# A change to a kernel

A Trainium2 kernel in raw Bass. Each change is traced through the code before it is run; then its result is given, and at the end why.

## The inputs

From the reference program:

~~~python
D_MODEL = 2048
BATCH = 1
SEQ = 256
DEPTH = 1
DEC_BATCH = 8
DEC_SEQ = 1
PAST_LEN = 2048
PAGE_SIZE = 128
S5_WIDTH = D_MODEL // 2
S5_GROUP = 16
S5_GROUPS = S5_WIDTH // S5_GROUP
S5_STATE = 64
HG_WIDTH = D_MODEL // 2
HG_HEAD_DIM = 128
HG_HEADS = HG_WIDTH // HG_HEAD_DIM
HG_CHUNK = 64
SPLIT_SIZES = (S5_WIDTH, HG_WIDTH, HG_WIDTH, HG_WIDTH, HG_WIDTH, D_MODEL, D_MODEL)
IN_COLS = sum(SPLIT_SIZES)
SPLIT_POINTS = tuple(np.cumsum(SPLIT_SIZES)[:-1].tolist())
N_GROUPS = 4
EXPERTS_PER_GROUP = 8
N_EXPERTS = N_GROUPS * EXPERTS_PER_GROUP
TOP_K = 2
D_EXPERT = 256
PLE_DIM = 256
DEEPNORM_ALPHA = (2 * DEPTH) ** 0.25
DEEPNORM_BETA = (8 * DEPTH) ** -0.25
LN_EPS = 1e-5
RMS_EPS = 1e-6
DT_MIN = 1e-3
DT_MAX = 1e-1
kernel_name = "s5_hgrn2_gated_parallel_hiermoe_decoder_step"
F32 = jnp.float32
~~~

The reference program's inputs, by name, type and shape:

~~~text
x_prompt: float32 [1, 256, 2048]
x_sample: float32 [8, 1, 2048]
p_prompt: float32 [1, 1, 256, 256]
p_sample: float32 [1, 8, 1, 256]
state_s5_re: float32 [1, 8, 64, 64]
state_s5_im: float32 [1, 8, 64, 64]
state_hgrn: float32 [1, 8, 8, 128, 128]
w_in: float32 [1, 2048, 9216]
s5_lambda_re: float32 [1, 64, 64]
s5_lambda_im: float32 [1, 64, 64]
s5_log_dt: float32 [1, 64]
s5_b_re: float32 [1, 64, 64, 16]
s5_b_im: float32 [1, 64, 64, 16]
s5_c_re: float32 [1, 64, 16, 64]
s5_c_im: float32 [1, 64, 16, 64]
s5_d: float32 [1, 1024]
s5_w_glu: float32 [1, 1024, 1024]
hg_lower_bounds: float32 [1, 1024]
hg_norm_gain: float32 [1, 128]
w_branch_a: float32 [1, 1024, 2048]
w_branch_b: float32 [1, 1024, 2048]
w_out: float32 [1, 2048, 2048]
ln1_gain: float32 [1, 2048]
ln1_bias: float32 [1, 2048]
w_group_router: float32 [1, 2048, 4]
b_group_router: float32 [1, 4]
w_expert_router: float32 [1, 2048, 32]
b_expert_router: float32 [1, 32]
w_exp_gate: float32 [1, 32, 2048, 256]
w_exp_up: float32 [1, 32, 2048, 256]
w_exp_down: float32 [1, 32, 256, 2048]
w_ple_proj: float32 [1, 256, 2048]
w_ple_gate: float32 [1, 2048, 2048]
ln2_gain: float32 [1, 2048]
ln2_bias: float32 [1, 2048]
~~~

## The kernel

This version passes the check below. Parts that the changes do not touch are left out, as marked.

~~~python
from contextlib import ExitStack
import numpy as np
import concourse.bass as bass
from concourse import mybir
F32 = mybir.dt.float32
F32R = mybir.dt.float32r
I32 = mybir.dt.int32
U32 = mybir.dt.uint32
ALU = mybir.AluOpType
ACT = mybir.ActivationFunctionType
AX_X = mybir.AxisListType.X
P = 128
D = 2048
KD = D // P
T = 256
NB = 8
NT = T + NB
HALF = 128
W = 1024
KW = W // P
NST = 32
HEADS = 8
HG = 4
GROUPS, EPG, FE = 4, 8, 256
NEXP = GROUPS * EPG
RM = 10
FILLERS = (40, 12)
FIXED = 8
WIDE = 12
PAIRS = [[2 * g, 2 * g + 1] for g in range(NEXP // 2)]
# ... lines 31 to 40 stand in the diff
NORM_ORDER = (2, 0, 1)
LEVELS = [1, 2, 4, 8, 16, 32, 64]
C_ID, C_LT, C_IO, C_MJ, C_MC, C_MB, C_CS = 0, 128, 256, 384, 388, 390, 392
C_RS = 408
C_MASK = C_RS + 512
C_END = C_MASK + 8 * 128
def shape_constants():
    r = np.arange(128)
    c = np.zeros((128, C_END), np.float32)
    c[:, C_ID:C_ID + 128] = np.eye(128)
    c[:, C_LT:C_LT + 128] = r[:, None] < r[None, :]
    c[:, C_IO:C_IO + 128] = r[None, :]
    c[:, C_MJ:C_MJ + 4] = (r[:, None] // 32) == np.arange(4)
    c[:, C_MC:C_MC + 2] = ((r[:, None] // 16) % 2) == np.arange(2)
    c[:, C_MB:C_MB + 2] = (r[:, None] // 64) == np.arange(2)
    for h in range(HG):
        c[:, C_CS + h * HG + h] = 1.0 / 128
        c[h, C_RS + h * 128:C_RS + (h + 1) * 128] = 1.0
    c[:, C_MASK:C_MASK + 128] = np.eye(128)
    for n, w in enumerate(LEVELS):
        s, t = r[:, None], r[None, :]
        c[:, C_MASK + (n + 1) * 128:C_MASK + (n + 2) * 128] = (
            (s // (2 * w) == t // (2 * w)) & (s // w % 2 == 0) & (t // w % 2 == 1))
    return c
RD = 4
RH = 2
BLK_IN, BLK_GLU, BLK_BB, BLK_BA, BLK_O, BLK_END = 0, 18, 20, 24, 28, 32
N_IN, N_GLU, N_BB, N_BA, N_O, N_END = 0, 72, 76, 84, 92, 108
SPLIT_IN = 8
def is_split(n):
# ... lines 71 to 73 left out
def build(nc, t, outs):
    base = (nc.sbuf_base + 63) // 64 * 64
    end = nc.sbuf_usable_end
    R_CONST = base
# ... lines 78 to 81 left out
    R_RAW = R_GAB + 2 * KD * NT * 4
    R_HI = R_RAW + RD * 8192
    R_AR = R_HI + RH * 8192
    assert R_AR + 59520 <= end
    used_const = [R_CONST]
    def at(name, off, shape, dt=F32):
        return nc.alloc_sbuf_tensor_at(name, shape, dt, offset=off)
    def const(name, shape, dt=F32):
        size = 4
        for s in shape[1:]:
            size *= s
        off = used_const[0]
        used_const[0] = off + (size + 31) // 32 * 32
        assert used_const[0] <= R_XT, name
        return at(name, off, shape, dt)
    ident = const("ident", [P, 128])
    lowtri = const("lowtri", [P, 128])
    iota = const("iota", [P, 128])
    ones = const("ones", [P, 128])
    small = const("small", [P, 24])
    maskJ, maskC, maskB = small[:, 0:4], small[:, 4:6], small[:, 6:8]
    colsel = small[:, 8:24].rearrange("p (h m) -> p h m", h=HG)
    rowsel_at = used_const[0]
    rowsel = const("rowsel", [HG, HG, 128])
    masks_at = used_const[0]
    masks = const("masks", [P, 8, 128])
    dskip = const("dskip", [P, KW])
    gnorm = const("gnorm", [P, 1])
    lbraw = const("lbraw", [P, KW])
    lb = const("lb", [P, KW])
# ... lines 112 to 118 stand in the diff
    ab = const("ab", [P, 2, NST])
    mag = const("mag", [P, NST])
    stats = const("stats", [P, 3, 4, 6])
    mv = const("mv", [P, 3, 2])
    rstd = const("rstd", [P, 3])
    nmr = const("nmr", [P, 3])
    XT = at("XT", R_XT, [P, KD, NT])
    U = at("U", R_Z, [P, KW, NT])
    Q = at("Q", R_Z + ZSZ, [P, KW, NT])
    FG = at("FG", R_Z + 2 * ZSZ, [P, KW, NT])
    IV = at("IV", R_Z + 3 * ZSZ, [P, KW, NT])
    G = at("G", R_Z + 4 * ZSZ, [P, KW, NT])
    GA = at("GA", R_GAB, [P, KD, NT])
    GB = at("GB", R_GAB + KD * NT * 4, [P, KD, NT])
    XH = at("XH", R_GAB, [P, KD, NT], F32R)
    XL = at("XL", R_GAB + KD * NT * 4, [P, KD, NT], F32R)
    raw = at("raw", R_RAW, [P, RD, 2048])
    lo = at("lo", R_RAW, [P, RD, 2048], F32R)
    hi = at("hi", R_HI, [P, RH, 2048], F32R)
    xtok = at("xtok", R_AR, [P, 3, D])
    Pr = at("Pr", R_AR, [P, NST, HALF])
    Pi = at("Pi", R_AR + 16384, [P, NST, HALF])
    BBT = at("BBT", R_AR + 32768, [P, 2, KW, 128])
    CT = at("CT", R_AR + 40960, [P, 2, KW, 128])
    wA = at("wA", R_AR + 49152, [P, 2, T])
    wB = at("wB", R_AR + 51200, [P, 2, T])
    ws = at("ws", R_AR + 53248, [P, 2, T])
    xst = at("xst", R_AR + 55296, [P, 2, 2, T])
    o = R_Z + 3 * ZSZ
    braw = at("braw", o, [P, 2, NST, 16])
# ... lines 149 to 184 left out
    YGL = at("YGL", R_AR + ZSZ, [P, KW, NT], F32R)
    YAH = at("YAH", R_AR + 2 * ZSZ, [P, KW, NT], F32R)
    YAL = at("YAL", R_AR + 3 * ZSZ, [P, KW, NT], F32R)
    YBH = at("YBH", R_AR + 4 * ZSZ, [P, KW, NT], F32R)
    YBL = at("YBL", R_AR + 5 * ZSZ, [P, KW, NT], F32R)
    MH = at("MH", R_Z + ZSZ, [P, KD, NT], F32R)
    ML = at("ML", R_Z + 3 * ZSZ, [P, KD, NT], F32R)
    htok = at("htok", R_AR, [P, 3, D])
    wrr = at("wrr", R_AR + 40960, [P, KD, 36])
    rbias = at("rbias", R_AR + 47104, [P, 36])
    pT = at("pT", R_AR + 50272, [P, 2, NT])
    ptok = at("ptok", R_AR + 52416, [P, 3, 256])
    HT = at("HT", R_XT, [P, KD, NT])
    plebuf = at("plebuf", sigtmp_at, [P, 4, NT])
    atok = at("atok", R_Z, [P, 3, D])
    hH = at("hH", R_AR + 24576, [P, 2, KD, 128], F32R)
    hL = at("hL", R_AR, [P, 2, KD, 128], F32R)
    hS = at("hS", R_AR + 52384, [P, KD, 128], F32R)
    assert R_AR + 52384 + 8192 <= end
    selm = at("selm", R_AR + 40960, [P, 2, 2, 256], F32R)
    sels = at("sels", R_AR + 45056, [P, 2, 256], F32R)
    SelT = at("SelT", R_AR + 47104, [P, 2, NT], F32R)
    outh = at("outh", R_AR + 16384, [P, 2, 512], F32R)
    outl = at("outl", R_AR + 20480, [P, 2, 512], F32R)
    Xg = at("Xg", R_Z + 24576, [P, KD, 256])
    mslot = [at(f"mslot{n}", off, [P, 2048]) for n, off in enumerate(
        [R_GAB + 8192 * q for q in range(4)] + [R_RAW + 8192 * q for q in range(4)] + [R_HI, R_HI + 8192])]
    gsil = at("gsil", masks_at, [P, FE])
    hid = at("hid", masks_at + 1024, [P, FE])
    hidT = at("hidT", masks_at + 2048, [P, 2, 128])
# ... lines 215 to 220 stand in the diff
    lnrow = at("lnrow", R_AR + 45568, [KD, 2, 128])
    wsum = at("wsum", R_AR + 46720, [P, 2, 36])
    wall = at("wall", R_AR + 47264, [P, 2, 36])
    diag = at("diag", sigtmp_at, [P, 2, NT])
    spread_ln = at("spread_ln", R_AR + 16384, [P, 2, NT])
    small_at = [rowsel_at]
    def router_small(name, shape, dt=F32):
        size = 4
        for x in shape[1:]:
            size *= x
        off = small_at[0]
        small_at[0] = off + (size + 31) // 32 * 32
        assert small_at[0] <= rowsel_at + 2048, name
        return at(name, off, shape, dt)
    logit = router_small("logit", [P, 3, 36])
    lg8 = router_small("lg8", [P, 3, 8])
    gmx = router_small("gmx", [P, 3, 8])
    gix = router_small("gix", [P, 3, 8], U32)
    gif = router_small("gif", [P, 3, 8])
    ing = router_small("ing", [P, 3, 8])
    emx = router_small("emx", [P, 3, 8])
    eix = router_small("eix", [P, 3, 8], U32)
    eif = router_small("eif", [P, 3, 8])
    gex = router_small("gex", [P, 3, 4])
    rsm = router_small("rsm", [P, 3, 8])
    ctmp = router_small("ctmp", [P, 3, 8])
    mem8 = router_small("mem8", [P, 2, 3, EPG])
    o = R_Z
    beats = at("beats", o, [P, NEXP - FIXED, NEXP - FIXED])
    key = at("key", o + 3200, [P, NEXP])
    place = at("place", o + 3328, [P, NEXP])
    whose = at("whose", o + 3456, [P, NEXP])
    total = at("total", o + 3584, [P, NEXP])
    choice = at("choice", o + 3712, [P, 2, 3, NEXP])
    spot = at("spot", o + 4480, [P, 2, 3, NEXP])
    spotid = at("spotid", o + 5248, [P, 2, 3])
    memn = at("memn", o + 5312, [P, 3, NEXP])
    over = at("over", o + 5696, [P, 6])
    inall = at("inall", o + 5728, [P, 3, NEXP])
    ln1 = const("ln1", [P, 2, KD])
    lnk = const("lnk", [P, 2, KD])
    warm = const("warm", [P, 1])
    oh = const("oh", [P, 3, GROUPS])
    mem = const("mem", [P, 3, NEXP])
    comb = const("comb", [P, 3, NEXP])
    rank = const("rank", [P, 3, NEXP])
    flagf = const("flagf", [P, 2])
    flag = const("flag", [P, 1], I32)
    order = const("order", [P, NEXP], I32)
    with ExitStack() as ctx:
        def sem(name):
            return ctx.enter_context(nc.semaphore(name))
        bank = [ctx.enter_context(nc.psum_tensor(f"bank{n}", [P, 512], F32)) for n in range(8)]
        s_const, s_id, s_vec = sem("const_loaded"), sem("identity_loaded"), sem("vectors_loaded")
# ... lines 275 to 280 stand in the diff
        acc_ready = sem("tile_summed")
        acc_read = [sem(f"bank{m}_read") for m in range(4)]
        sig_ready = sem("sigmoid_ready")
        misc_ready = sem("side_bank_ready")
        misc_read = {b: sem(f"side_bank{b}_read") for b in (4, 5, 6, 7)}
        chain = sem("vector_chain")
        xh_done, xt_done = sem("x_high_done"), sem("x_split_done")
        a_hi, a_lo, a_raw = sem("act_high"), sem("act_low"), sem("act_raw")
        s_ones = sem("ones_set")
        lb_diff, lb_exp = sem("lower_bound_diff"), sem("lower_bound_exp")
        dt_exp, dt_wide = sem("dt_exp"), sem("dt_wide")
        ang_ready, trig_done, abs_done = sem("angle_ready"), sem("trig_done"), sem("abs_done")
        tab_part, tab_done = sem("table_products"), sem("table_sums")
        blk_ready, ublk_ready = sem("block_forms_ready"), sem("sample_u_ready")
        bu_ready, bu_read = sem("bu_ready"), sem("bu_read")
        xt_ready, xt_used = sem("s5_x_ready"), sem("s5_x_used")
        yt_ready, gelu_done = sem("y_ready"), sem("gelu_done")
        outT, st_out = sem("states_transposed"), sem("stores_done")
        h_k, h_q, h_sc, h_scread = sem("hg_k_ready"), sem("hg_level_ready"), sem("hg_scores"), sem("hg_scores_read")
        h_kts, h_blk, h_new = sem("hg_k_decayed"), sem("hg_v_spread"), sem("hg_state_new")
        h_stq = [sem("hg_state_in0"), sem("hg_state_in1")]
        h_sto = [sem("hg_state_out0"), sem("hg_state_out1")]
        h_ms, h_sqrt, h_rstd = sem("hg_ms"), sem("hg_sqrt"), sem("hg_rstd")
        h_fin, h_done = sem("hg_final"), sem("hg_done")
        hpre, stat_done = sem("h_pre_ready"), sem("stats_taken")
        ln_var, ln_sq, ln_nmr = sem("variance"), sem("deviation"), sem("ln_scalars")
        gained = sem("gained")
        norm_act = sem("normalized")
        w_gained, diag_ready = sem("router_weights_scaled"), sem("diagonals_ready")
        ht_mul, ht_done = sem("features_normalized"), sem("features_ready")
# ... lines 311 to 352 left out
        misc = {}
# ... lines 354 to 356 left out
        def block_of(rnd, g):
            for blk, groups in enumerate(BLOCKS[rnd]):
                if g in groups:
                    return blk, groups.index(g), g == groups[-1]
# ... lines 361 to 378 left out
        for rnd, plan in enumerate(PLANS):
            for g, experts in enumerate(plan):
                for s in range(4):
# ... lines 382 to 384 left out
                    if rnd == 0 and g in PLE_AT:
                        ple_places(PLE_AT[g], PLE_SLICE.get(s, ()))
# ... lines 387 to 402 left out
        def side_read(eng, name):
            n, b, use = misc[name]
# ... lines 405 to 416 left out
        def _(pe):
            ring = [4, 5, 6, 7]
            def side(name):
# ... lines 420 to 422 left out
                misc[name] = (len(misc), b, uses[b])
# ... lines 424 to 428 left out
            def mm(out, w, x, start, stop):
                return nc.tensor.matmul(out, w, x, start=start, stop=stop)
# ... lines 431 to 435 left out
            for k in range(KD):
# ... lines 437 to 439 left out
                for tt, (t0, tn) in enumerate(TOK):
                    last = nc.tensor.transpose(b[:, t0:t0 + tn], xtok[0:tn, tt, k * 128:(k + 1) * 128],
                                               ident[0:tn, 0:tn])
# ... lines 443 to 486 left out
            def hgrn(hg, p):
                H0 = hg * HG
                if p == 0:
                    for c in range(2):
                        b = side(("v", hg, c))
                        for hh in range(HG):
                            last = nc.tensor.transpose(b[:, hh * 128:(hh + 1) * 128],
                                                       IV[:, H0 + hh, c * 128:(c + 1) * 128], ident[:, :])
                        last.then_inc(misc_ready, 1)
                    pe.wait_ge(h_k, hg + 1)
                    for name, src, h0 in (("sv", IV, H0), ("sk", kk, 0)):
                        b = side((name, hg))
                        for hh in range(HG):
                            last = nc.tensor.transpose(b[0:NB, hh * 128:(hh + 1) * 128],
                                                       src[:, h0 + hh, T:NT], ident[:, :])
# ... lines 502 to 518 left out
                if p == 8:
                    pe.wait_ge(h_kts, hg + 1)
                    for c in range(2):
                        b = side(("k", hg, c))
                        for hh in range(HG):
                            last = nc.tensor.transpose(b[:, hh * 128:(hh + 1) * 128],
                                                       kt[:, 0, hh, c * 128:(c + 1) * 128], ident[:, :])
# ... lines 526 to 570 left out
            for c in range(N_GLU):
                if c == 1:
                    pe.wait_ge(dt_wide, 1)
                    b = side("par")
                    for i in range(3):
                        last = nc.tensor.transpose(b[:, 32 * i:32 * i + 32], parnat[:, i, :],
                                                   ident[0:32, 0:32])
                    last.then_inc(misc_ready, 1)
                if c == 5 or c == 6:
                    pe.wait_ge(blk_ready, c - 4)
                    for ri in range(2):
                        for half in range(2):
                            b = side((c, ri, half))
                            for q in range(4):
                                k = half * 4 + q
                                last = nc.tensor.transpose(
                                    b[:, q * 128:(q + 1) * 128],
                                    yblk[:, ri].rearrange("p t c -> p (t c)")[:, k * 128:(k + 1) * 128],
                                    ident[:, :])
                            last.then_inc(misc_ready, 1)
                if c == 7:
                    b = side("s")
                    for q in range(4):
                        last = nc.tensor.transpose(b[:, q * 128:(q + 1) * 128], snat[:, q // 2, q % 2, :],
                                                   ident[:, :])
# ... lines 596 to 619 left out
                if c == S5_END:
# ... lines 621 to 624 left out
                    for ri in range(2):
                        last = nc.tensor.transpose(b[0:NST, ri * 128:(ri + 1) * 128], fin[:, ri, :],
                                                   ident[:, :])
                    last.then_inc(misc_ready, 1)
                    b = side("xso")
                    for q in range(4):
                        last = nc.tensor.transpose(b[:, q * 128:(q + 1) * 128],
                                                   xs[:, q // 2, (q % 2) * 128:(q % 2 + 1) * 128], ident[:, :])
# ... lines 633 to 665 left out
            for k in range(2):
                for tt, (t0, tn) in enumerate(TOK):
                    last = nc.tensor.transpose(b2[k][:, t0:t0 + tn], ptok[0:tn, tt, k * 128:(k + 1) * 128],
                                               ident[0:tn, 0:tn])
# ... lines 670 to 672 left out
            for i in range(2):
                last = nc.tensor.transpose(b[:, i * KD:(i + 1) * KD], lnrow[:, i, :], ident[0:KD, 0:KD])
# ... lines 675 to 685 left out
            def to_tokens(name, src, ready):
                def go(j):
                    pe.wait_ge(ready, j + 1)
                    for tt, (t0, tn) in enumerate(TOK):
                        b = side((name, j, tt))
                        for q in range(4):
                            last = nc.tensor.transpose(b[0:tn, q * 128:(q + 1) * 128],
                                                       src[:, 4 * j + q, t0:t0 + tn], ident[:, :])
# ... lines 694 to 697 left out
            def logits_by_token():
                b = side("log")
                pe.wait_ge(logT_read, 1)
                for tt, (t0, tn) in enumerate(TOK):
                    last = nc.tensor.transpose(b[0:tn, tt * 36:(tt + 1) * 36], logT[:, t0:t0 + tn],
                                               ident[0:36, 0:36])
# ... lines 704 to 764 left out
            def ple_tokens(cb):
                pe.wait_ge(ple_mul, 4 * cb + 4)
                for tt, (t0, tn) in enumerate(TOK):
                    b = side(("ple", cb, tt))
                    for q in range(4):
                        last = nc.tensor.transpose(b[0:tn, q * 128:(q + 1) * 128], plebuf[:, q, t0:t0 + tn],
                                                   ident[:, :])
# ... lines 772 to 778 left out
            def rest(j):
                for tt, (t0, tn) in enumerate(TOK):
                    b = side(("rest", j, tt))
                    for q in range(4):
                        last = nc.tensor.transpose(b[0:tn, q * 128:(q + 1) * 128], HT[:, 4 * j + q, t0:t0 + tn],
                                                   ident[:, :])
                    last.then_inc(misc_ready, 1)
            def slots(rnd, g):
# ... lines 787 to 792 left out
                for tt, (t0, tn) in enumerate(TOK):
                    last = nc.tensor.transpose(b[:, t0:t0 + tn], sel[tt], ident[0:tn, 0:tn])
# ... lines 795 to 899 left out
            def turn(rnd, g):
                b = side(("hid", rnd, g))
                pe.wait_ge(hid_done, first_group[rnd] + g + 1)
                for j in range(2):
                    last = nc.tensor.transpose(b[:, j * 128:(j + 1) * 128], hid[:, j * 128:(j + 1) * 128],
                                               ident[:, :])
                last.then_inc(misc_ready, 1)
            def expert_round(rnd):
                groups = len(PLANS[rnd])
# ... lines 909 to 913 left out
                for g in range(groups):
                    nxt = next_block(rnd, g)
                    def between(s):
                        if g >= 2 and s < 2:
                            scatter(rnd, g - 2, 2 * s)
                            scatter(rnd, g - 2, 2 * s + 1)
                        if (rnd, g) == (0, REST_AT):
                            rest(s)
                        if (rnd, g, s) == (0, 0, 1):
                            counts()
                        if nxt is not None:
                            gather(rnd, nxt, 2 * s)
                            gather(rnd, nxt, 2 * s + 1)
                        if s == 2:
                            slots(rnd, g)
                        if (rnd, g, s) == (0, 0, 2):
                            spread_scalars()
                        if (rnd, g, s) == (0, groups - 1, 3):
                            norm_rows(0)
                        if rnd == 0 and g in PLE_AT:
                            for kq in PLE_SLICE.get(s, ()):
                                ple_gate(PLE_AT[g], kq)
                            if s == 3:
                                ple_projection(PLE_AT[g])
                    gate_up(rnd, g, between)
                    if g:
                        down(rnd, g - 1)
                    if rnd == 0 and g in PLE_AT:
                        ple_tokens(PLE_AT[g])
                    turn(rnd, g)
                for nb in range(4):
# ... lines 945 to 956 stand in the diff
            more = pe.value_load(flag[0:1, 0:1], min_val=0, max_val=1)
            with pe.If(more > 0):
                for rnd in range(1, len(PLANS)):
                    expert_round(rnd)
                norm_rows(1)
        @block.sync
        def _(sp):
            cc = t["consts"]
            def small_inputs():
                with nc.allow_non_contiguous_dma(reason="three short vectors, a feature on each partition"):
                    sp.dma_start(dskip[:, :], t["s5_d"][0].rearrange("(k p) -> p k", p=P)).then_inc(s_vec, 16)
                    sp.dma_start(lbraw[:, :], t["hg_lower_bounds"][0].rearrange("(k p) -> p k", p=P)).then_inc(
                        s_vec, 16)
                    sp.dma_start(gnorm[:, :], t["hg_norm_gain"][0].rearrange("(k p) -> p k", p=P)).then_inc(s_vec, 16)
                for i, n in enumerate(("s5_b_re", "s5_b_im")):
                    sp.dma_start(braw[:, i], t[n][0].rearrange("(t g) n c -> (g n) t c", g=2)).then_inc(s_bc, 16)
                for i, n in enumerate(("s5_c_re", "s5_c_im")):
                    sp.dma_start(craw[:, i], t[n][0].rearrange("(k g) c n -> (g c) k n", g=8)).then_inc(s_bc, 16)
                for i, n in enumerate(("state_s5_re", "state_s5_im")):
                    sp.dma_start(snat[:, i], t[n][0].rearrange("(r b) (t g) n -> (b t) r (g n)", r=2, g=2)).then_inc(
                        s_bc, 16)
                sp.dma_start(lowtri[:, :], cc[:, C_LT:C_LT + 128]).then_inc(s_const, 16)
                sp.dma_start(iota[:, :], cc[:, C_IO:C_IO + 128]).then_inc(s_const, 16)
                sp.dma_start(small[:, :], cc[:, C_MJ:C_MJ + 24]).then_inc(s_const, 16)
                sp.dma_start(rowsel[:, :, :], cc[0:HG, C_RS:C_RS + 512].rearrange("p (h n) -> p h n", h=HG)).then_inc(
                    s_const, 16)
                sp.dma_start(masks[:, :, :], cc[:, C_MASK:C_END].rearrange("p (h n) -> p h n", h=8)).then_inc(
                    s_const, 16)
            sp.dma_start(ident[:, :], cc[:, C_ID:C_ID + 128]).then_inc(s_id, 16)
            for i in range(2):
# ... lines 987 to 1024 left out
            def expert_round(rnd):
# ... lines 1026 to 1048 left out
                for g in range(len(plan)):
# ... lines 1050 to 1053 left out
                    for s in range(4):
                        gate_up_load(g, s)
                        if rnd == 0 and g in PLE_AT:
                            ple_load(PLE_AT[g], PLE_SLICE.get(s, ()))
# ... lines 1058 to 1079 left out
        def _(pool):
            def state_view(x, h):
                return x[0, :, h].rearrange("b k v -> k b v")
            for k in range(KD):
                side_read(pool, ("x", k))
                nc.gpsimd.tensor_tensor(XL[:, k, :], XT[:, k, :], XH[:, k, :].bitcast(F32),
                                        ALU.subtract).then_inc(xt_done, 1)
            pool.wait_ge(trig_done, 3)
            for n, w in enumerate(LEVELS[:-1]):
                cr = Pr[:, :, w - 1:w].to_broadcast([P, NST, w])
                ci = Pi[:, :, w - 1:w].to_broadcast([P, NST, w])
                for i, (dst, x, y, op) in enumerate(((Pr, cr, ci, ALU.subtract), (Pi, ci, cr, ALU.add))):
# ... lines 1092 to 1109 left out
            for h in range(HEADS):
# ... lines 1111 to 1113 left out
                if h + 2 < HEADS:
                    pool.wait_ge(misc_ready, misc[("o", hg, hh)][0] + 1)
# ... lines 1116 to 1137 left out
            for i, n in enumerate(("ln2_gain", "ln2_bias")):
                pool.dma_start(ln2row[8 * i:8 * i + 8, :], t[n][0].rearrange("(r n) -> r n", r=8)).then_inc(ln2_ld, 16)
# ... lines 1140 to 1150 left out
        def _(act):
            def side(name):
                n, b, use = misc[name]
                act.wait_ge(misc_ready, n + 1)
                return bank[b], misc_read[b]
            for k in range(KD):
                b, read = side(("x", k))
                nc.scalar.activation(XH[:, k, :], b[:, 0:NT], ACT.Copy).then_inc(xh_done, 1)
                if k == 7:
                    act.wait_ge(landed[0], 16)
                    nc.scalar.activation(hi[:, 0, :], raw[:, 0, :], ACT.Copy).then_inc(hi_done, 1)
            act.wait_ge(s_par, 48)
            nc.scalar.activation(dtn[:, :], dtn[:, :], ACT.Exp).then_inc(dt_exp, 1)
            def high(n):
# ... lines 1165 to 1169 left out
                nc.scalar.activation(hi[:, s % RH, :], raw[:, n % RD, :], ACT.Copy).then_inc(hi_done, 1)
            def hgrn(hg, p):
                if p == 0:
                    for n, name in enumerate((("v", hg, 0), ("v", hg, 1), ("sv", hg), ("sk", hg))):
                        b, read = side(name)
                        if n < 2:
                            nc.scalar.activation(vtok[:, n].rearrange("p h v -> p (h v)"), b[:, :],
                                                 ACT.Copy).then_inc(read, 1)
                        else:
                            nc.scalar.activation((svtok, sktok)[n - 2][:, :], b[0:NB, :], ACT.Copy).then_inc(
                                read, 1)
                if p == 8:
                    for c in range(2):
                        b, read = side(("k", hg, c))
                        nc.scalar.activation(ktok[:, c].rearrange("p h v -> p (h v)"), b[:, :],
                                             ACT.Copy).then_inc(read, 1)
                if p == 9:
                    b, read = side(("S", hg, 0))
                    nc.scalar.activation(S0[:, :, :].rearrange("p h v -> p (h v)"), b[:, :],
                                         ACT.Copy).then_inc(read, 1)
                if 11 <= p <= 14:
                    hh = p - 11
                    b, read = side(("o", hg, hh))
                    nc.scalar.activation(O4[:, hh, :], b[:, 0:NT], ACT.Copy)
# ... lines 1194 to 1197 left out
            for c in range(N_GLU):
# ... lines 1199 to 1211 left out
                if c == 5 or c == 6:
                    for ri in range(2):
                        for half in range(2):
                            b, read = side((c, ri, half))
                            dst = (BBT, CT)[c - 5][:, ri, half * 4:half * 4 + 4, :].rearrange("p k n -> p (k n)")
                            nc.scalar.activation(dst, b[:, :], ACT.Copy,
                                                 scale=-1.0 if c == 6 and ri else 1.0).then_inc(read, 1)
                if c == 7:
                    b, read = side("s")
                    nc.scalar.activation(sT[:, :, :].rearrange("p r n -> p (r n)"), b[:, :], ACT.Copy).then_inc(
# ... lines 1222 to 1227 left out
                if c % 4 == 3:
                    for m in range(4):
# ... lines 1230 to 1244 left out
                        nc.scalar.activation(dst, src, ACT.Copy if z in (0, 3) else ACT.Sigmoid).then_inc(
                            acc_read[m], 1)
            def bulk(xh, xraw, ready):
                act.wait_ge(*ready)
                nc.scalar.activation(xh, xraw, ACT.Copy).then_inc(a_hi, 1)
# ... lines 1250 to 1255 left out
            for n in range(N_GLU, N_END):
# ... lines 1257 to 1272 left out
                if n == N_O:
                    for k in range(2):
                        b, read = side(f"p{k}")
                        nc.scalar.activation(pT[:, k, :], b[:, 0:NT], ACT.Copy).then_inc(read, 1)
                def to_htok(j):
                    for tt, (t0, tn) in enumerate(TOK):
                        b, read = side(("h", j, tt))
                        act.wait_ge(stat_done, 3 * j + tt + 1)
                        nc.scalar.activation(by_feature(htok[0:tn, tt, :])[:, 32 * j:32 * j + 32, :],
                                             b[0:tn, :].rearrange("p (f k) -> p f k", k=KD),
                                             ACT.Copy).then_inc(read, 1)
# ... lines 1284 to 1288 left out
                if n == N_END - 1:
                    to_htok(3)
                    act.wait_ge(logT_done, 1)
                    nc.scalar.activation(logT[:, :], bank[7][0:36, 0:NT], ACT.Copy).then_inc(logT_read, 1)
# ... lines 1293 to 1305 left out
            nc.scalar.activation(hS[0:NB], by_k(htok[0:NB, 2, :]), ACT.Copy).then_inc(h_high, 1)
            for tt in range(2):
                nc.scalar.activation(hH[:, tt], by_k(htok[:, tt, :]), ACT.Copy).then_inc(h_high, 1)
# ... lines 1309 to 1315 left out
            def ple_sigmoid(cb):
                if cb:
                    act.wait_ge(misc_ready, misc["ple", cb - 1, 2][0] + 1)
# ... lines 1319 to 1324 left out
            def slots(rnd, g):
                b, read = side(("st", rnd, g))
                nc.scalar.activation(SelT[:, g % 2, :], b[:, 0:NT], ACT.Copy).then_inc(read, 1)
# ... lines 1328 to 1330 left out
                for i in range(ne):
                    rows = slice(width * i, width * (i + 1))
                    last = nc.scalar.activation(combg[rows, g % 2:g % 2 + 1], b[rows, i:i + 1], ACT.Copy)
                last.then_inc(read, 1)
            def gather(rnd, blk, u):
                b, read = side(("ga", rnd, blk, u))
                n = 128 * len(BLOCKS[rnd][blk])
                for k in range(2 * u, 2 * u + 2):
                    cs = slice(k % 2 * 256, k % 2 * 256 + n)
                    last = nc.scalar.activation(Xg[:, k, 0:n], b[:, cs], ACT.Identity, bias=ln1[:, 1, k:k + 1],
                                                scale=ln1[:, 0, k:k + 1])
                last.then_inc(read, 1)
            def store(rnd, g):
                for nb in range(4):
                    down_done(act, rnd, g, nb)
                    if nb >= 2:
                        act.wait_ge(misc_ready, misc["sc", rnd, g, nb - 2, 2][0] + 1)
                    elif first_group[rnd] + g:
                        act.wait_ge(misc_ready, misc[("sc", *group_before(rnd, g), nb + 2, 2)][0] + 1)
                    else:
                        act.wait_ge(sel_ready, 2)
                    nc.scalar.activation(outh[:, nb % 2, :], bank[nb][:, :], ACT.Copy).then_inc(out_high, 1)
            def silu(rnd, g):
                gate_up_done(act, rnd, g)
                nc.scalar.activation(gsil[:, :], bank[4][:, 0:FE], ACT.Silu).then_inc(silu_done, 1)
            def turn(rnd, g):
                b, read = side(("hid", rnd, g))
                nc.scalar.activation(hidT[:, :, :].rearrange("p j s -> p (j s)"), b[:, 0:256], ACT.Copy).then_inc(
                    read, 1)
            def expert_round(rnd):
                groups = len(PLANS[rnd])
                if rnd == 1:
                    act.wait_ge(f_out, 6)
                for u in range(8):
                    gather(rnd, 0, u)
                for g in range(groups):
                    nxt = next_block(rnd, g)
                    early = 6 if nxt is not None else 0
                    if g >= 2:
                        store(rnd, g - 2)
                    if (rnd, g) == (0, 1):
                        features()
                    for u in range(early):
                        gather(rnd, nxt, u)
                    slots(rnd, g)
                    silu(rnd, g)
                    if (rnd, g) == (0, groups - 1):
# ... lines 1378 to 1383 stand in the diff
                store(rnd, groups - 2)
                store(rnd, groups - 1)
            def norm_rows(again):
                for r in range(8):
                    b, read = side(("row", again, r))
                    if r == 0:
                        gate_up_done(act, *((4, len(PLANS[4]) - 1) if again else (0, len(PLANS[0]) - 1)))
                    nc.scalar.activation(ln2[:, r // 4, (r % 4) * 512:(r % 4 + 1) * 512], b[:, :],
                                         ACT.Copy).then_inc(read, 1)
            def final_norm(again):
                act.wait_ge(f_var, again + 1)
                nc.scalar.activation(rstd[:, :], rstd[:, :], ACT.Sqrt).then_inc(f_sq, 1)
            expert_round(0)
            nc.scalar.activation(warm[:, :], ones[:, 0:1], ACT.Sqrt)
            final_norm(0)
            act.wait_ge(flag_ready, 1)
            more = act.value_load(flag[0:1, 0:1], min_val=0, max_val=1)
            with act.If(more > 0):
                for rnd in range(1, len(PLANS)):
                    expert_round(rnd)
                norm_rows(1)
                final_norm(1)
        @block.vector
        def _(dve):
            v = nc.vector
            count = [0]
            told = flagf[:, 1:2]
            def link(ins):
                count[0] += 1
                ins.then_inc(chain, 1)
            def settle():
                dve.wait_ge(chain, count[0])
            def side(name):
                n, b, use = misc[name]
                dve.wait_ge(misc_ready, n + 1)
                return bank[b], misc_read[b]
            def low(n):
                s = split_count(n)
                dve.wait_ge(hi_done, s + 1)
                v.tensor_tensor(lo[:, n % RD, :], raw[:, n % RD, :], hi[:, s % RH, :].bitcast(F32),
                                ALU.subtract).then_inc(lo_done, 1)
# ... lines 1425 to 1431 left out
            def lower_bounds():
# ... lines 1433 to 1437 left out
                link(v.tensor_tensor(lb[:, :], oml[:, :], oml[:, :], ALU.subtract))
# ... lines 1439 to 1441 left out
            def params_1():
# ... lines 1443 to 1452 left out
                link(v.tensor_scalar(par[:, 6], par[:, 6], magic, None, ALU.subtract))
# ... lines 1454 to 1460 left out
            def params_2():
# ... lines 1462 to 1482 left out
                link(v.tensor_tensor(par[:, 12], par[:, 12], par[:, 13], ALU.subtract))
# ... lines 1484 to 1487 left out
            def input_matrix():
# ... lines 1489 to 1491 left out
                for ri, (x, y, op) in enumerate(((0, 1, ALU.subtract), (1, 0, ALU.add))):
# ... lines 1493 to 1510 left out
            def last_powers(i):
# ... lines 1512 to 1516 left out
                dst, x, y, op = ((Pr, cr, ci, ALU.subtract), (Pi, ci, cr, ALU.add))[i]
# ... lines 1518 to 1529 left out
            def sample_states():
# ... lines 1531 to 1536 left out
                for ri, (x, y, op) in enumerate(((ar, ai, ALU.subtract), (ai, ar, ALU.add))):
# ... lines 1538 to 1548 left out
            def s5(tau):
# ... lines 1550 to 1563 left out
                link(v.tensor_tensor(wA[:, 1], wA[:, 1], wB[:, 0], ALU.subtract))
# ... lines 1565 to 1568 left out
                for h in range(2):
# ... lines 1570 to 1577 left out
                    link(v.tensor_tensor(x[:, 0, hs], x[:, 0, hs], wB[:, 1, hs], ALU.subtract))
# ... lines 1579 to 1649 left out
            def spread(hg, hh):
                side_read(dve, ("sv", hg))
                v.tensor_tensor(svblk[:, :, :],
                                svtok[:, hh * 128:(hh + 1) * 128].unsqueeze(1).to_broadcast([NB, NB, 128]),
                                ident[0:NB, 0:NB].unsqueeze(2).to_broadcast([NB, NB, 128]),
# ... lines 1655 to 1740 left out
            for c in range(N_GLU):
# ... lines 1742 to 1747 left out
                if c == 1:
                    params_1()
                    dve.wait_ge(s_vec, 48)
                    v.tensor_tensor(lbraw[:, :], lbraw[:, :], lbraw[:, :], ALU.subtract).then_inc(lb_diff, 1)
# ... lines 1752 to 1789 left out
            for i in range(2):
                js = slice(4 * i, 4 * i + 4)
                dve.wait_ge(a_hi, 1 + i)
                v.tensor_tensor(YGL[:, js, :], U[:, js, :], YGH[:, js, :].bitcast(F32),
                                ALU.subtract).then_inc(a_lo, 1)
            dve.wait_ge(a_hi, 3)
            v.tensor_tensor(YBL[:, :, :], G[:, :, :], YBH[:, :, :].bitcast(F32), ALU.subtract).then_inc(a_lo, 1)
            def groups_of_tokens():
# ... lines 1798 to 1819 left out
                v.tensor_tensor(gex[:, :, :], logit[:, :, 0:4], gmx[:, :, 0:1].to_broadcast([P, 3, 4]),
                                ALU.subtract).then_inc(gm_neg, 1)
# ... lines 1822 to 1828 left out
            def experts_of_tokens():
# ... lines 1830 to 1841 left out
                v.tensor_tensor(rsm[:, :, 0], emx[:, :, 1], emx[:, :, 0], ALU.subtract).then_inc(e_diff, 1)
# ... lines 1843 to 1871 left out
            def order_of_experts():
                n = NEXP - FIXED
                later = slice(FIXED, NEXP)
                link(v.scalar_tensor_tensor(out=key[:, :], in0=total[:, :], scalar=float(NEXP),
                                            in1=iota[:, 0:NEXP], op0=ALU.mult, op1=ALU.subtract))
# ... lines 1877 to 1948 left out
            def select(rnd, blk):
                plan = PLANS[rnd]
                groups = BLOCKS[rnd][blk]
                if blk >= 2:
                    dve.wait_ge(misc_ready, misc["cg", rnd, BLOCKS[rnd][blk - 2][-1]][0] + 1)
                n, width = 128 * len(groups), 128 // len(plan[groups[0]])
                ne = n // width
                buf, es = blk % 2, slice(plan[groups[0]][0], plan[groups[0]][0] + ne)
# ... lines 1957 to 1975 left out
            for n in range(N_GLU, N_END):
                for ahead in ahead_of(n):
                    low(ahead)
                if N_GLU < n <= N_BB and n % 2 == 0:
# ... lines 1980 to 1982 left out
                    v.tensor_tensor(YAL[:, js, :], U[:, js, :], YAH[:, js, :].bitcast(F32),
                                    ALU.subtract).then_inc(a_lo, 1)
                if N_BA < n <= N_O and n % 2 == 0:
# ... lines 1986 to 1988 left out
                    v.tensor_tensor(ML[:, js, :], GA[:, js, :], MH[:, js, :].bitcast(F32),
                                    ALU.subtract).then_inc(a_lo, 1)
# ... lines 1991 to 2071 left out
            def diagonals():
                for i, scalar in enumerate((rstd, nmr)):
                    for tt, (t0, tn) in enumerate(TOK):
                        last = v.tensor_scalar(diag[0:tn, i, t0:t0 + tn], ident[0:tn, 0:tn], scalar[0:tn, tt:tt + 1],
                                               None, ALU.mult)
                last.then_inc(diag_ready, 1)
            def h_low(tt, half):
                ks = slice(8 * half, 8 * half + 8)
                v.tensor_tensor(hL[:, tt, ks], by_k(htok[:, tt, :])[:, ks], hH[:, tt, ks].bitcast(F32),
                                ALU.subtract).then_inc(split_done, 1)
            def h_lows():
                dve.wait_ge(h_high, 3)
                dve.wait_ge(misc_ready, misc["ga", 0, 0, 7][0] + 1)
                v.tensor_tensor(hS[32:32 + NB], by_k(htok[0:NB, 2, :]), hS[0:NB].bitcast(F32),
                                ALU.subtract).then_inc(split_done, 1)
# ... lines 2087 to 2112 left out
            def ple_add(cb):
                for tt, (t0, tn) in enumerate(TOK):
                    b, read = side(("ple", cb, tt))
                    cs = slice(cb * 512, (cb + 1) * 512)
                    v.tensor_tensor(atok[0:tn, tt, cs], atok[0:tn, tt, cs], b[0:tn, :], ALU.add).then_inc(read, 1)
                for tt in range(3):
                    side_read(dve, ("ple", cb, tt))
# ... lines 2120 to 2141 left out
            def store(rnd, g, nb):
                dve.wait_ge(out_high, 4 * (first_group[rnd] + g) + nb + 1)
                v.tensor_tensor(outl[:, nb % 2, :], bank[nb][:, :], outh[:, nb % 2, :].bitcast(F32),
                                ALU.subtract).then_inc(out_low, 1)
            def give_back(rnd, g, more=False):
                store(rnd, g, 0)
                store(rnd, g, 1)
                scatter(rnd, g, 0)
                store(rnd, g, 2)
                scatter(rnd, g, 1)
                if more:
                    rest(0)
                store(rnd, g, 3)
                scatter(rnd, g, 2)
                scatter(rnd, g, 3)
                if more:
                    for j in range(1, 4):
                        rest(j)
            def hidden(rnd, g):
                dve.wait_ge(silu_done, first_group[rnd] + g + 1)
                side_read(dve, ("cg", rnd, g))
                v.scalar_tensor_tensor(out=hid[:, :], in0=bank[4][:, FE:2 * FE], scalar=combg[:, g % 2:g % 2 + 1],
                                       in1=gsil[:, :], op0=ALU.mult, op1=ALU.mult).then_inc(hid_done, 1)
            def expert_round(rnd):
                groups = len(PLANS[rnd])
                if rnd:
                    for tt, (t0, tn) in enumerate(TOK):
                        for cs, taken in ((slice(0, FIXED), 64 if rnd > 1 else 32), (slice(FIXED, WIDE), 64),
                                          (slice(WIDE, NEXP), 64 if rnd > 1 else 32)):
                            link(v.tensor_scalar(rank[0:tn, tt, cs], rank[0:tn, tt, cs], -float(taken), None,
                                                 ALU.add))
                    settle()
                    dve.wait_ge(misc_ready, misc["cg", rnd - 1, len(PLANS[rnd - 1]) - 1][0] + 1)
# ... lines 2175 to 2181 stand in the diff
                    hidden(rnd, g)
                    if (rnd, g) == (0, 0):
                        features()
# ... lines 2185 to 2190 stand in the diff
                give_back(rnd, groups - 2)
                if rnd == 0:
                    last_give_back(groups - 1)
                else:
                    give_back(rnd, groups - 1)
            tail = sem("final_chain")
            done = [0]
            def final_link(ins):
                done[0] += 1
                ins.then_inc(tail, 1)
            def row_statistics(nb):
                for tt, (t0, tn) in enumerate(TOK):
                    final_link(v.bn_stats(stats[0:tn, tt, nb, :], atok[0:tn, tt, nb * 512:(nb + 1) * 512]))
            def last_give_back(g):
                store(0, g, 0)
                store(0, g, 1)
                scatter(0, g, 0)
                scatter(0, g, 1)
                side_read(dve, ("sc", 0, g, 0, 2))
                side_read(dve, ("sc", 0, g, 0, 1))
                side_read(dve, ("sc", 0, g, 0, 0))
                row_statistics(0)
                store(0, g, 2)
                for tt in range(3):
                    side_read(dve, ("sc", 0, g, 1, tt))
                row_statistics(1)
                scatter(0, g, 2)
                store(0, g, 3)
                for tt in range(3):
                    side_read(dve, ("sc", 0, g, 2, tt))
                row_statistics(2)
                scatter(0, g, 3)
                row_statistics(3)
            def final_norm(again):
# ... lines 2225 to 2238 left out
                for tt, (t0, tn) in enumerate(TOK):
                    for step in range(2):
                        for half in range(2):
                            cs = slice(1024 * half, 1024 * (half + 1))
                            if step == 0:
                                v.scalar_tensor_tensor(out=ynorm[0:tn, tt, cs], in0=atok[0:tn, tt, cs],
                                                       scalar=mv[0:tn, tt, 0:1], in1=ln2[0:tn, 0, cs],
                                                       op0=ALU.subtract, op1=ALU.mult).then_inc(gained, 1)
# ... lines 2247 to 2281 left out
~~~

## The check

Each version is built for the chip and then run in the instruction-level simulator with its race detector on. The run must end, and the outputs must be finite and agree with the reference within bounds. A version can fail by a data race, a semaphore race, a deadlock, NaN or inf, wrong values, a read of memory that it has not written, or a refusal by the build. The simulator fills memory that was never written with NaN and refuses most reads of bytes that still belong to an earlier tile.

## Change 1, to the kernel above

~~~diff
--- before.py
+++ after.py
@@ -31,10 +31,10 @@
 QUADS = [[WIDE + 4 * g + i for i in range(4)] for g in range((NEXP - WIDE) // 4)]
 PLANS = [[[0, 1, 2, 3], [4, 5, 6, 7]] + QUADS[:2] + PAIRS[4:6] + QUADS[2:]] + [PAIRS] * 4
 BLOCKS = [[[0, 1], [2, 3], [4, 5], [6, 7], [8]]] + [[[2 * b, 2 * b + 1] for b in range(len(PAIRS) // 2)]] * 4
-PLE_AT = {2: 0, 3: 1, 6: 2, 7: 3}
-REST_AT = 8
+PLE_AT = {1: 0, 2: 1, 6: 2, 7: 3}
+REST_AT = 3
 FIRST_GATHER = {0: (0, 1, 2), 1: (3, 4), 2: (5, 6, 7), 3: ()}
-PLE_SLICE = {1: (0,), 2: (1,), 3: (2, 3)}
+PLE_SLICE = {1: (0,), 2: (1, 2), 3: (3,)}
 ALPHA = 2.0 ** 0.25
 LN_EPS, RMS_EPS = 1e-5, 1e-6
 TOK = [(0, 128), (128, 128), (256, 8)]
@@ -112,7 +112,9 @@
     oml = const("oml", [P, KW])
     sigtmp_at = used_const[0]
     sigtmp = const("sigtmp", [P, 2, NT])
+    xs_at = used_const[0]
     xs = const("xs", [P, 2, 256])
+    fin_at = used_const[0]
     fin = const("fin", [P, 2, NST])
     finT_at = used_const[0]
     finT = const("finT", [NST, 2, 128])
@@ -215,6 +217,9 @@
     combg = at("combg", masks_at + 3072, [P, 2])
     ln2 = at("ln2", R_Z + 24576, [P, 2, D])
     ln2row = at("ln2row", finT_at, [16, 256])
+    rowhi = at("rowhi", xs_at, [16, 256], F32R)
+    rowlo = at("rowlo", xs_at + 1024, [16, 256], F32R)
+    pick = at("pick", fin_at, [16, 16], F32R)
     ynorm = at("ynorm", R_GAB, [P, 3, D])
     logT = at("logT", R_Z + 40960, [36, NT])
     wrb = at("wrb", R_AR + 43264, [P, KD, 36])
@@ -275,6 +280,7 @@
         s_x = [sem("x_left_loaded"), sem("x_right_loaded")]
         s_par, s_bc = sem("s5_params_loaded"), sem("s5_bc_loaded")
         ln_ld, p_ld, r_ld, ln2_ld = sem("ln1_loaded"), sem("p_loaded"), sem("router_loaded"), sem("ln2_loaded")
+        row_high, row_low = sem("norm_rows_high"), sem("norm_rows_low")
         landed = [sem(f"chunk_landed{s}") for s in range(RD)]
         m_land = [sem(f"expert_chunk_landed{n}") for n in range(RM)]
         hi_done, lo_done, chunk_used = sem("high_done"), sem("low_done"), sem("chunk_used")
@@ -945,12 +951,13 @@
                     scatter(rnd, groups - 2, nb)
                 down(rnd, groups - 1, lambda nb: scatter(rnd, groups - 1, nb))
             def norm_rows(again):
-                pe.wait_ge(ln2_ld, 32)
+                pe.wait_ge(row_low, 1)
                 for r in range(8):
                     b = side(("row", again, r))
                     for q in range(2):
-                        last = mm(b[:, q * 256:(q + 1) * 256], ident[0:16, 2 * r + q:2 * r + q + 1].to_broadcast([16, 128]),
-                                  ln2row[:, :], True, True)
+                        one = pick[:, 2 * r + q:2 * r + q + 1].to_broadcast([16, 128])
+                        mm(b[:, q * 256:(q + 1) * 256], one, rowhi[:, :], True, False)
+                        last = mm(b[:, q * 256:(q + 1) * 256], one, rowlo[:, :], False, True)
                     last.then_inc(misc_ready, 1)
             expert_round(0)
             pe.wait_ge(flag_ready, 1)
@@ -1378,6 +1385,10 @@
                         norm_rows(0)
                     for u in range(early, 8 if nxt is not None else early):
                         gather(rnd, nxt, u)
+                    if (rnd, g) == (0, 3):
+                        act.wait_ge(ln2_ld, 32)
+                        nc.scalar.activation(pick[:, :], ident[0:16, 0:16], ACT.Copy)
+                        nc.scalar.activation(rowhi[:, :], ln2row[:, :], ACT.Copy).then_inc(row_high, 1)
                     if rnd == 0 and g in PLE_AT:
                         ple_sigmoid(PLE_AT[g])
                     turn(rnd, g)
@@ -2175,7 +2186,7 @@
                     select(rnd, 0)
                     select(rnd, 1)
                 for g in range(groups):
-                    if (rnd, g) == (0, 2):
+                    if (rnd, g) == (0, 1):
                         dve.wait_ge(zeroed, 6)
                     if g >= 2:
                         give_back(rnd, g - 2, (rnd, g) == (0, REST_AT))
@@ -2185,6 +2196,10 @@
                     nxt = next_block(rnd, g)
                     if nxt is not None and nxt + 1 < len(BLOCKS[rnd]):
                         select(rnd, nxt + 1)
+                    if (rnd, g) == (0, 3):
+                        dve.wait_ge(row_high, 1)
+                        v.tensor_tensor(rowlo[:, :], ln2row[:, :], rowhi[:, :].bitcast(F32),
+                                        ALU.subtract).then_inc(row_low, 1)
                     if rnd == 0 and g in PLE_AT:
                         ple_product(PLE_AT[g])
                         ple_add(PLE_AT[g])
~~~

### Trace

1. The diff in order.
 - PLE_AT moves two of its groups from 2 and 3 to 1 and 2. REST_AT goes from 8 to 3. PLE_SLICE puts quarters 1 and 2 at s=2 and quarter 3 at s=3.
 - `xs_at` and `fin_at` are recorded.
 - `rowhi`, `rowlo` and `pick` are new F32R views over `xs` and `fin`.
 - Semaphores `row_high` and `row_low` are added.
 - PE `norm_rows` waits `row_low` and issues two matmuls per half row.
 - ScalarE at (0,3) waits `ln2_ld` 32 and writes `pick` and `rowhi`.
 - VectorE's `zeroed` wait moves from g=2 to g=1.
 - VectorE at (0,3) writes `rowlo`.

2. Space of the views. `xs` is [P,2,256] fp32, 2048 bytes; `rowhi` takes bytes 0-1023 and `rowlo` 1024-2047, so both fit exactly. `fin` is [P,2,32], 256 bytes; `pick` needs 64. `ln2row` lies at `finT_at`, [NST,2,128], 1024 bytes, and is not overlapped by `pick`, because `fin` is padded to 256 and `finT` follows it. No `const` size changes, so every later offset stays.

3. Are `xs` and `fin` dead by round 0? Their printed PE readers are the transposes at `c == S5_END` inside `for c in range(N_GLU)`. ScalarE reaches (0,3) after much work that depends on later PE output, for example `side(("ga", rnd, blk, u))`, issued after those transposes in PE order. The Trainium skill states that matmuls complete in program order, so a wait on a later `misc_ready` covers them. VectorE writers of `fin` precede those transposes. No new const claims those bytes. The old `ln2row` load on GpSimd already reuses `finT`.

4. `ln2row` is written by two GpSimd DMAs, rows 0-7 and 8-15, each incrementing by 16; the wait for 32 is the full count. VectorE reads `ln2row` after `row_high` 1, which ScalarE raises after its own wait for 32. The order from the DMA through ScalarE to VectorE is transitive.

5. `pick` carries no increment of its own; only the following `rowhi` does. Does `row_high` cover `pick`? The skill calls ScalarE's queue strict FIFO, and engine updates fire at completion; the next activation's completion follows that of the previous one. The kernel uses the same form in `combg` and `gather`, where `last.then_inc` covers earlier activations. PE waits `row_low`, which follows `row_high`, so `pick`, `rowhi` and `rowlo` are all ordered before it.

6. Operands. `pick[:, i:i+1].to_broadcast([16,128])` is a stationary operand of F32R, with moving `rowhi` [16,256] F32R: dtypes match. `pick` is 0 or 1, exact in any rounding. `rowhi` is the rounded row and `rowlo` is the remainder; their sum restores the row. VectorE reads `ln2row` and `rowhi.bitcast(F32)`, both from partition 0, so there is no quadrant difference. Output is an F32R tile, as `lo` is elsewhere.

7. PSUM flags. For q=0 the pair is start True then False over columns 0-255; then q=1 starts over 256-511 and clears the bank's bits. The q=0 group is finished by then, and data is not cleared. The second matmul of q=1 touches only its own columns, whose bits are set. Sums are right.

8. `row_low` is incremented once, in round 0; `norm_rows(1)` also waits for 1, still satisfied. PE calls `norm_rows(0)` in `between(3)` of g=groups-1=8. PLANS[0] has 2+2+2+3 = 9 groups: two fours, `QUADS[:2]`, `PAIRS[4:6]` (experts 8-11), `QUADS[2:]` with QUADS = (32-12)/4 = 5, so 3. So g=8 is the last and `row_low` at g=3 precedes it without a cycle: it needs GpSimd's `ln2_ld` DMAs, and ScalarE and VectorE at g=3, which need PE's g=3 work, earlier on PE.

9. REST_AT = 3. PE runs `rest(s)` at g=3 for s=0..3, each making three side banks that VectorE drains in `give_back(rnd, 1, True)` at g=3. Side banks are the ring 5-7 in round 0, allocated by use with a `misc_read` wait. Order on PE at g=3: s=0: scatter(1,0), scatter(1,1), rest(0); s=1: scatter(1,2), scatter(1,3), rest(1); then rest(2), slots, rest(3). VectorE: scatter 0, scatter 1, rest(0), scatter 2, scatter 3, rest(1..3). The orders agree.

10. Between those PE ops lie gathers, drained by ScalarE, at s=0..2 u=0..5 and s=3 u=6,7. In ScalarE, `early=6` gathers precede `slots` and `silu`, and the last two follow. At old REST_AT=8, `next_block(0, 8)` presumably gave None, so no gathers mixed with rest. At g=3, BLOCKS suggests block 2 (groups 4,5) is gathered there. Can a cycle form? VectorE in `give_back` waits on `out_high` for g=1, from ScalarE's `store(0,1)` at g=3, which waits `misc["sc",0,1,nb-2,2]` from PE. PE's scatter(1,2) needs VectorE's `outl` after nb=2, preceded on VectorE by the stores of nb=0 and 1 and scatter 0. ScalarE's store nb=2 needs sc 0's transmission from PE. All forward. ScalarE does gathers after the stores; PE reaches gathers 0 and 1 after scatters 0 and 1, and the later gathers after all the scatters that the stores feed. Gather banks wait for ring predecessors drained by VectorE `rest` or `scatter`, themselves next in VectorE's list. VectorE's rest(1..3) waits only PE. Scatter 3 needs ScalarE's store nb=3, before gathers. No cycle.

11. What does `rest` read and write? PE transposes `HT[:, 4j+q]` and VectorE adds into `atok`. HT must be ready: `features()` on ScalarE runs at (0,1) and on VectorE after hidden at (0,0). Does PE wait for HT before rest at g=3? PE's `rest(j)` has no wait of its own. PLE gating formerly began at g=2, and `ple_gate` likely waits `ht_done`, since it multiplies HT features. Its lines are left out. At g=1 the PE now runs ple_gate at s=1..3, which needs HT; ScalarE `features()` is at its g=1 before `slots`/`silu`, VectorE's in g=0 after hidden. If `ple_gate` reads HT it likely waits already.

12. Does PE at g=1 with a wait for features block ScalarE? ScalarE features at (0,1) comes before the early gathers, so from PE it needs nothing later than g=0's work. PE at g=1 s=0 gathers first, needing free banks; ScalarE drains them after features. Features precedes everything there, so no cycle shows.

13. PLE weights: PE reads `mslot` chunks in ring order. SP's `expert_round` loads with `ple_load(PLE_AT[g], PLE_SLICE.get(s, ()))` after `gate_up_load(g, s)`, and `ple_places` is called in a loop of the same shape. All three use the tables, so counts follow. PE calls `gather` and `slots` before gates, but those use no chunks.

14. PLE banks. `ple_gate` at s=2 now emits kq 1 and 2 together. `plebuf` is [P,4,NT]. `ple_sigmoid(cb)` runs after the gathers on ScalarE; any ring banks taken by gates would stay held until then. At g=1, where block 1 is gathered, PE order is s=1: gather 2,3, gate 0; s=2: gather 4,5, slots, gates 1 and 2; s=3: gather 6,7, gate 3, projection. ScalarE drains slots, silu, gathers 6,7, then sigmoids.

15. The hazard: gather 6,7 sits between gates in PE order while ScalarE takes it before the sigmoids. With four ring banks minus bank 4 for gate_up (`bank[4]` used by silu), PE's gathers 6,7 need banks which gates 0..2 may hold, and those are freed only after gather 6,7 on ScalarE. `next_block` at g=1 gives block 1, at g=2 perhaps None. Formerly g=3 with block 2 had PLE with gates 0 and 1 before gather 6,7 (s=3), and gates 2,3 after; now three gates precede it. Whether gates use ring sides or other banks (accumulators 0-3 are `down`'s) is in lines left out; ring minus bank 4 would be 5,6,7, and three outstanding gates would then fill it. Also `silu` needs gate_up finished, and ScalarE waits it before gather 6,7; PE issues gather 6,7 in `between(3)`, which is possibly before or after the last s part.

16. The unseen piece: a gate's result could share one bank. Two results of NT=264 fp32 exceed 512 columns, so each takes its own bank.

17. The same count at g=6 and 7: g=7 precedes block [8], so block 4 is gathered at g=7 (or 6) with PLE too, under the same slice.

18. The `zeroed` wait at g=1 precedes ple_add, the first `atok` add; it asks 6 DMAs by GpSimd. It closes. `atok` memory R_Z overlaps router scratch `beats`, and zeroing order is unseen but unchanged.

19. Forecast: the row split closes by `row_low`. The remaining doubt is the ring at s=2, which the printed lines do not decide; ring bank reuse follows the `side` discipline, and the retuned slices look sized for three PLE pieces. No printed line shows a failure, and the forecast is that it passes; the riskiest new access is PE's read of `rowlo` over `xs`, closed by `pe.wait_ge(row_low, 1)`.

Verdict before the run: it passes the check (chance of passing: 66 in 100).

### Result

The version read memory that it had not written, or went out of bounds.

~~~text
RuntimeError: Attempt to read data for sbuf tensor pick_167 (id: 124) accessed memory that's potentially conflicting with
  - plebuf_138 (line 88, 
~~~

## Trying a fix

The message is cut after `line 88, `; it says that a read of `pick_167` (id 124) meets bytes of `plebuf_138`. From `sigtmp_at`, `sigtmp` takes 2112 bytes, `xs` bytes 2112-4159, `fin` starts at 4160. `plebuf`, 4*264*4 = 4224 bytes, covers all `xs` and the 64 bytes of `pick`. The change splits the rows at g=3, but PLE at g=6 and 7 rewrites `plebuf` before PE's `norm_rows(0)` at g=8. `rowhi` and `rowlo` suffer too. The `(0, 3)` blocks set it off. The split must follow PE's last `plebuf` read yet precede g=8, where VectorE and ScalarE work may depend on PE passing `norm_rows`. ScalarE's `turn` at g=7 waits for a transpose later than `ple_tokens`; splitting there keeps the views and needs no new space.

~~~diff
--- before.py
+++ after.py
@@ -1386,11 +1386,11 @@
                     for u in range(early, 8 if nxt is not None else early):
                         gather(rnd, nxt, u)
-                    if (rnd, g) == (0, 3):
+                    if rnd == 0 and g in PLE_AT:
+                        ple_sigmoid(PLE_AT[g])
+                    turn(rnd, g)
+                    if (rnd, g) == (0, max(PLE_AT)):
                         act.wait_ge(ln2_ld, 32)
                         nc.scalar.activation(pick[:, :], ident[0:16, 0:16], ACT.Copy)
                         nc.scalar.activation(rowhi[:, :], ln2row[:, :], ACT.Copy).then_inc(row_high, 1)
-                    if rnd == 0 and g in PLE_AT:
-                        ple_sigmoid(PLE_AT[g])
-                    turn(rnd, g)
                 store(rnd, groups - 2)
                 store(rnd, groups - 1)
@@ -2197,11 +2197,11 @@
                     if nxt is not None and nxt + 1 < len(BLOCKS[rnd]):
                         select(rnd, nxt + 1)
-                    if (rnd, g) == (0, 3):
+                    if rnd == 0 and g in PLE_AT:
+                        ple_product(PLE_AT[g])
+                        ple_add(PLE_AT[g])
+                    if (rnd, g) == (0, max(PLE_AT)):
                         dve.wait_ge(row_high, 1)
                         v.tensor_tensor(rowlo[:, :], ln2row[:, :], rowhi[:, :].bitcast(F32),
                                         ALU.subtract).then_inc(row_low, 1)
-                    if rnd == 0 and g in PLE_AT:
-                        ple_product(PLE_AT[g])
-                        ple_add(PLE_AT[g])
                 give_back(rnd, groups - 2)
                 if rnd == 0:
~~~

At g=7 `turn` puts the three writes after the last `plebuf` reads, and no printed later write touches them. VectorE waits only after `ple_add` has drained its banks, so PE reaches `turn`, ScalarE raises `row_high`, and `row_low` precedes `norm_rows` at g=8 without a cycle. Increment counts and space stay the same. The failed read lies in `norm_rows`, so the retuned PLE and REST placement likely ran. A left-out view over `xs`, or the precision of the row sums, remains a risk. Chance of passing: 86 in 100.

The patched version passed the check.

The run confirms that the split may stand after `turn` in group 7. The printed calls run PLE in round 0 alone, so this is a cure, though not run on a chip; the lines inside `ple_sigmoid` and `ple_product` that write `plebuf` are left out. It gives up the slack between groups 3 and 7. One reading is too strict: "yet precede g=8". PE waits for `row_low` in `between(3)`, so fills ahead of `silu` and `hidden` in group 8 would also be in time.

## Why change 1 failed

The rule that decides is the check's refusal of a read of bytes that another tile now owns. Before the change `norm_rows` read `ident` and `ln2row` directly. `ln2row` lies at `finT_at`, 4416 bytes past `sigtmp_at`, beyond the end of `plebuf`.

By the code's addresses a chip would be harmed too (not run): the selectors and rows would hold PLE values, giving wrong norm rows.

The trace in hindsight. Step 3 asked whether `xs` and `fin` are dead and answered with "No new const claims those bytes". It checked only `const` allocations and earlier users. `at("plebuf", sigtmp_at, [P, 4, NT])` was not measured, though step 14 quoted its shape.

Step 5 established that the fills precede PE's read, but asked nothing about later writes to those bytes, and step 19 leaned on that same wait. Step 19's "No printed line shows a failure" was false, since the line that places `plebuf` is printed. Its claims that the row split "closes by `row_low`" and that the read of `rowlo` is "closed by" that wait were false too: the wait orders the fills before the read and does not keep PLE from writing in between. Step 18's "6 DMAs" does not follow from the wait: a DMA's completion adds at least 16, so a wait for 6 does not count six of them, and the increments of `zeroed` are in left-out lines. Step 2's byte sums are right for the views' own hosts but leave out the tile laid over them. Step 15 left a ring doubt open; the patched version keeps the same `PLE_AT` and `PLE_SLICE` and passes, so that doubt did not become a fault in the check.

To carry over. When a change places a tile over bytes believed dead, compute the byte range of every `at(...)` view, not only the named hosts. For each view that overlaps the new tile, check that nothing it wrote before the new fill is still to be read after it, and that it writes nothing there between the fill and the new tile's last read.
